# A change to a kernel

A Trainium2 kernel in raw Bass. Each change is traced through the code before it is run; then its result is given, and at the end why.

## The inputs

From the reference program:

~~~python
D_MODEL = 1024
BATCH = 1
SEQ = 256
DEPTH = 2
EPS = 1e-6
ROPE_THETA = 10000.0
D_FF = 2816
CONV_K = 4
BLOCK = 128
D_MIX = 2 * D_MODEL
SSD_WIDTH = D_MIX // 2
SSD_HEAD_DIM = 64
SSD_HEADS = SSD_WIDTH // SSD_HEAD_DIM
SSD_GROUPS = 2
SSD_STATE = 128
SSD_CONV_DIM = SSD_WIDTH + 2 * SSD_GROUPS * SSD_STATE
SSD_CHUNK = 128
ML_WIDTH = D_MIX - SSD_WIDTH
ML_HEADS = 4
ML_V_DIM = ML_WIDTH // ML_HEADS
ML_QK_DIM = ML_V_DIM // 2
ML_CHUNK = 128
HY_SPLITS = (SSD_WIDTH, SSD_CONV_DIM, SSD_HEADS, ML_HEADS * ML_QK_DIM, ML_HEADS * ML_QK_DIM,
             ML_WIDTH, ML_WIDTH, ML_HEADS, ML_HEADS)
HY_IN = sum(HY_SPLITS)
ATT_HEAD_DIM = 64
ATT_HEADS = D_MODEL // ATT_HEAD_DIM
IDX_HEADS = ATT_HEADS // 2
IDX_DIM = ATT_HEAD_DIM
TOPK_MAX = 256
SA_SPLITS = (ATT_HEADS * ATT_HEAD_DIM, ATT_HEAD_DIM, ATT_HEAD_DIM, IDX_HEADS * IDX_DIM, IDX_DIM, IDX_HEADS)
SA_IN = sum(SA_SPLITS)
N_EVEN = (DEPTH + 1) // 2
N_ODD = DEPTH // 2
GRID_W = 64
NA_HEADS = 8
NA_HEAD_DIM = 64
def setup_inputs(seed=0):
    out = dict(first_inputs(seed))
    for name, value in second_inputs(seed + 1).items():
        if name != "x":
            out[name + "_2"] = value
    return out
def setup_inputs(seed=0):
    import zlib
    import numpy as np
    out = dict(_drawn_inputs(seed))
    spreads = {}
    factors = {'hy_conv_b': 2.89,
     'hy_d_skip': 3.611,
     'hy_igate_bias': 64.0,
     'hy_mlstm_norm': 3.438,
     'sa_q_norm': 8.0,
     'sa_k_norm': 8.0,
     'na_q_norm_2': 8.0,
     'na_k_norm_2': 8.0,
     'na_rpb_2': 5.971,
     'gla_gf_up_2': 2.669,
     'gla_gf_bias_2': 22.546,
     'gla_gb_bias_2': 43.04,
     'gla_out_norm_2': 3.886,
     'mla_cq_norm_2': 8.0,
     'mla_ckv_norm_2': 8.0,
     'mla_q_norm_2': 8.0,
     'mla_k_norm_2': 8.0,
     'ffn2_norm_2': 2.696,
     'gla_gb_up_2': 8.0}
    for name, (base, spread) in spreads.items():
        noise = np.random.default_rng([zlib.crc32(name.encode()), seed]).standard_normal(out[name].shape)
        drawn = base * np.exp(spread * noise) if base else spread * noise
        out[name] = __import__('jax').numpy.asarray(drawn.astype(out[name].dtype))
    for name, factor in factors.items():
        out[name] = (out[name] * factor).astype(out[name].dtype)
    return out
~~~

## The kernel

This version passes the check below. Parts that the changes do not touch are left out, as marked.

~~~python
from contextlib import ExitStack
import concourse.bass as bass
import numpy as np
from concourse import mybir
F32 = mybir.dt.float32
F32R = mybir.dt.float32r
BF16 = mybir.dt.bfloat16
I32 = mybir.dt.int32
ALU = mybir.AluOpType
ACT = mybir.ActivationFunctionType
AX = mybir.AxisListType
P = 128
S = 256
TT = S // P
D = 1024
KD = D // P
# ... lines 17 to 21 left out
SLOTS = 4
LEAD = 3
SLOT = 2048
LOOP = 12
COLS = 256
CHUNKS = FF // COLS
SSD_W = 1024
SSD_H = 16
SSD_G = 2
# ... lines 31 to 34 left out
ML_H = 4
# ... lines 36 to 54 left out
GRID_W, WIN_R, WIN_C = 64, 8, 16
ROWS = S // GRID_W
NA_H = 8
RPB_R, RPB_C = 2 * WIN_R - 1, 2 * WIN_C - 1
GLA_H, GLA_DK, GLA_DV, GLA_C = 4, 64, 128, 64
MLA_H, MLA_NOPE, MLA_R, MLA_DV = 4, 128, 64, 128
MLA_QK = MLA_NOPE + MLA_R
Z_NQ, Z_NK, Z_NV = 0, 512, 1024
Z_GQ, Z_GK, Z_GV, Z_GR, Z_GL = 1536, 1792, 2048, 2560, 3072
Z_CQ, Z_CKV, Z_KR, Z_GT = 3104, 3360, 3616, 3680
Z_IN = Z_GT
Z_TILES = (12, 13, 14, 0, 1, 2, 3, 10, 11, 4, 5, 6, 7, 8, 9)
Z_W = [min(COLS, Z_IN - i * COLS) for i in Z_TILES]
G_FFN, G_MIX, G_FFN1, G_MIX2, G_FFN2 = 0, 32, 48, 64, 80
G_CW, G_CB, G_SSD, G_ML, G_GLA, G_CQ, G_CKV = 96, 144, 156, 164, 172, 174, 178
# ... lines 70 to 72 left out
R_GB, R_MQ, R_MK = 256, 768, 960
N_ROW = 1152
C_ID, C_CAUS_T, C_INV = 0, 128, 256
N_EARLY = 288
C_CAUS, C_WIN, C_LE, C_GT, C_GE, C_LT = 288, 800, 864, 992, 1120, 1248
# ... lines 78 to 98 left out
    for at, m in ((C_LE, i <= j), (C_GT, i > j), (C_GE, i >= j), (C_LT, i < j)):
        c[:, at:at + P] = same & m
    half = MLA_R // 2
# ... lines 102 to 110 left out
        self.at = {}
    def __call__(self, sem, n=1):
        self.at[sem.name] = self.at.get(sem.name, 0) + n
# ... lines 114 to 116 left out
        self.next, self.uses, self.filled = 0, [0] * 4, [0] * 4
    def take(self, by_piece=False):
        b = self.next
        self.next = (b + 1) % 4
        self.uses[b] += 1
        self.filled[b] += not by_piece
        return b
# ... lines 124 to 126 left out
        self.see, self.banks, self.piece = Tally(), Banks(), 0
    def link(self, ins):
        ins.then_inc(self.step, 1)
        self.e.wait_ge(self.step, self.see(self.step))
# ... lines 131 to 133 left out
def two_blocks(nc, A, out):
    with ExitStack() as ctx:
# ... lines 136 to 140 left out
        hT = sb("hT", [P, 2, KD, S], F32R)
# ... lines 142 to 152 left out
            cst = sb("cst", [P, ML_H, ML_VA], where=m)
        with ExitStack() as m:
# ... lines 155 to 161 stand in the diff
        heads_in = sb("heads_in", [SSD_H, 2])
        gate_bias = sb("gate_bias", [GATES, 1])
        zeros = sb("zeros", [P, P], BF16)
        ones = sb("ones", [SSD_H, P])
# ... lines 166 to 168 left out
        squares = sb("squares", [P, 2048])
        sums = silu_gate[:, 0, 0:S]
        one_col = sb("one_col", [P, 1])
        root_col = sb("root_col", [P, TT])
# ... lines 173 to 175 left out
        up_parts = squares[:, 1024:2048].rearrange("p (f s) -> p f s", s=S)
        stat = sb("stat", [P, 4, 32])
# ... lines 178 to 183 stand in the diff
        with ExitStack() as m:
            later_const = sb("later_const", [P, N_CONST - N_EARLY], where=m)
            rows = sb("rows", [P, N_ROW], where=m)
            gate_up = sb("gate_up", [16, 2, 256], where=m)
        ctx.enter_context(nc.sbuf_tensor("later_room", [P, TT * SSD_W + ML_H * S], F32))
# ... lines 189 to 217 left out
        with ExitStack() as m:
            soft = sb("soft", [P, 3, TT, S], where=m)
            soft_pT = sb("soft_pT", [P, 2, 512], where=m)
            soft_m = sb("soft_m", [P, 2, 2, TT], where=m)
# ... lines 222 to 240 left out
            mix = sb("mix", [P, TT, D], where=m)
            gt = sb("gt", [P, TT, D], where=m)
# ... lines 243 to 253 left out
            brT = gated[:, :, :, :].rearrange("p q a (k s) -> p q (a k) s", s=S)
# ... lines 255 to 258 left out
            k_turned = gt[:, 0, 768:896].rearrange("p (a c) -> p a c", a=TT)
            k_squares = mix[:, 0, :]
# ... lines 261 to 275 stand in the diff
        full = [sem(f"bank_full{i}") for i in range(4)]
        taken = [sem(f"bank_taken{i}") for i in range(4)]
        piece_done = sem("piece_done")
# ... lines 279 to 283 left out
        na_score, na_biased, na_max, na_exp, na_norm = (
            sem("na_score_full"), sem("na_biased"), sem("na_max_ready"), sem("na_exp_ready"), sem("na_norm_ready"))
        na_flip, na_flipped, na_value, na_hi, na_lo = (
            sem("na_flip_full"), sem("na_flipped"), sem("na_value_full"), sem("na_out_hi"), sem("na_out_lo"))
        na_src, mla_src, c_squares, c_roots = sem("na_src"), sem("mla_src"), sem("c_squares"), sem("c_roots")
        gl_in, gl_log, gl_decays = sem("gl_in"), sem("gl_log"), sem("gl_decays")
        gla_ke, gla_qk, gla_state, go_ready, gr_ready = (
            sem("gla_ke"), sem("gla_qk"), sem("gla_state"), sem("go_ready"), sem("gr_ready"))
        gt_free, mla_max, mla_norm = sem("gt_free"), sem("mla_max"), sem("mla_norm")
# ... lines 293 to 298 left out
        acc_full, acc_taken = sem("acc_full"), sem("acc_taken")
        x_ready, hT_hi, hT_ready = sem("x_ready"), sem("hT_hi"), sem("hT_ready")
        x_squares, sums_ready, sums_full = sem("x_squares"), sem("sums_ready"), sem("sums_full")
        root_col_ready, root_row_full, root_row_ready = sem("root_col_ready"), sem("root_row_full"), sem("root_row_ready")
        gate_scaled, gate_out, up_out = sem("gate_scaled"), sem("gate_out"), sem("up_out")
        mix_ready = sem("mix_ready")
# ... lines 305 to 312 left out
        norm_src, squares_ready = sem("norm_src"), sem("squares_ready")
# ... lines 314 to 319 left out
        ident = const[:, C_ID:C_ID + P]
# ... lines 321 to 325 left out
        def bank_of(b):
            return bank[:, b, :]
        def halves(b, w=COLS):
            return bank[:, b, :].rearrange("p (a c) -> p a c", a=2)[:, :, 0:w]
        def acc2():
            return acc[:, :, :].rearrange("p (a b) c -> p a (b c)", a=TT)
# ... lines 332 to 339 left out
        def claim(t, by_piece=False):
            b = t.banks.take(by_piece)
            if t.banks.uses[b] > 1:
                t.e.wait_ge(taken[b], t.banks.uses[b] - 1)
            return b
        def filled(t):
            b = t.banks.take()
            t.e.wait_ge(full[b], t.banks.filled[b])
            return b
        def load(t, src, i=None):
# ... lines 350 to 365 left out
        def split_hi(t, n, i=None):
            if n < len(PIECES):
                size = PIECES[n]
                t.e.wait_ge(raw_in[n % SLOTS], later(16 * (n // SLOTS + 1), i, 16 * LOOP // SLOTS))
                t.e.activation(part_hi[:, n % SLOTS, 0:size], raw[:, n % SLOTS, 0:size], ACT.Copy).then_inc(hi_ready, 1)
        def split_lo(t, n, i=None):
            if n < len(PIECES):
                size = PIECES[n]
                t.e.wait_ge(hi_ready, later(n + 1, i, LOOP))
                t.e.tensor_tensor(part_lo[:, n % SLOTS, 0:size], raw[:, n % SLOTS, 0:size],
                                  part_hi[:, n % SLOTS, 0:size].bitcast(F32), ALU.subtract).then_inc(lo_ready, 1)
        def next_hi(t):
            t.piece += 1
            split_hi(t, t.piece - 1 + LEAD)
        def next_lo(t):
            t.piece += 1
            split_lo(t, t.piece - 1 + LEAD)
        def through(t):
            return SLOTS + t.piece
        def arrived(t, i=None, n=None):
            if n is None:
                n = t.piece
                t.piece += 1
            t.e.wait_ge(lo_ready, later(n + 1, i, LOOP))
            return n % SLOTS
        def slot_cols(s, part, w=COLS):
            return parts[part][:, s, 0:KD * w].rearrange("p (k c) -> p k c", k=KD)
        def slot_rows(s, part, n=D):
            return parts[part][:, s, 0:2 * n].rearrange("p (k c) -> p k c", k=2)
        PASSES = ((0, 0), (0, 1), (1, 0))
# ... lines 396 to 429 left out
        def down_tile(pe, rows_hl, moving, d, first, last):
            for g, w in PASSES:
                mm = pe.matmul(acc[:, d // 2, (d % 2) * S:(d % 2 + 1) * S], rows_hl(w)[:, d * P:(d + 1) * P], moving(g),
                               start=(first and d % 2 == 0 and g + w == 0), stop=(last and g == 1),
                               skip_group_check=True)
            return mm
# ... lines 436 to 539 left out
        def acc_is_free(t):
            t.e.wait_ge(acc_taken, 4 * t.acc_uses)
            t.e.wait_ge(root_row_ready, t.roots)
            t.acc_uses += 1
# ... lines 544 to 618 left out
        def rms_scalar(t, src, n, d):
            act = t.e
            act.wait_ge(norm_src, t.see(norm_src))
            sq = squares[:, 0:n * d]
            if len(src.shape) == 3:
                sq = sq.rearrange("p (n d) -> p n d", n=n)
            else:
                sq = sq.rearrange("p (a n d) -> p a n d", a=TT, d=d)
            act.activation(sq, src, ACT.Square).then_inc(squares_ready, 1)
            t.see(squares_ready)
        def root_vector(t, total, d, last_factor=False):
# ... lines 630 to 646 left out
            if last_factor:
# ... lines 648 to 657 stand in the diff
            y = root_vector(t, stat[:, 0, 0:n], d)
# ... lines 659 to 667 stand in the diff
                yb = y.rearrange("p (a n) -> p a n", a=TT).unsqueeze(3).to_broadcast([P, TT, n // TT, d])
            t.link(dve.tensor_tensor(src, src, yb, ALU.mult))
        def flip_tensor(t, src, n, rows_out=P, order=None):
# ... lines 671 to 698 left out
        def flip_scalar(t, dst, n, scale=None, rows_out=P):
# ... lines 700 to 710 left out
        def flip_vector(t, dst, n, scale=None, rows_out=P):
# ... lines 712 to 715 left out
        def split_flip_scalar(t, dst, n, scale=None):
# ... lines 717 to 724 left out
        def split_flip_vector(t, dst, n, scale=None, signal=True):
# ... lines 726 to 738 left out
        def project_tensor(t, widths, feature_major=False, hT_k=None, root=False):
# ... lines 740 to 762 left out
        def project_scalar(t, dsts, func=ACT.Copy):
            for dst in dsts:
                b = t.banks.take(by_piece=True)
                next_hi(t)
                t.e.wait_ge(piece_done, through(t))
                for a in range(TT):
                    ins = t.e.activation(dst[:, a, :], halves(b, dst.shape[-1])[:, a, :], func,
                                         scale=root_col[:, a:a + 1])
                ins.then_inc(taken[b], 1)
        def project_vector(t, n):
            for _ in range(n):
                t.banks.take(by_piece=True)
                next_lo(t)
# ... lines 776 to 779 left out
        def project_rows_vector(t, dsts, scale=1.0):
# ... lines 781 to 787 left out
        def down_tensor(t, actT, n, hT_k=None):
            pe = t.e
            acc_is_free(t)
            for k0 in range(0, n, 2):
                s = arrived(t)
                for d in range(KD):
                    for k in (k0, k0 + 1):
                        if hT_k and d == 0:
                            hT_k(k)
                        mm = down_tile(pe, lambda w: slot_rows(s, w)[:, k - k0, :], lambda g: actT[:, g, k, :], d, k == 0,
                                       k == n - 1)
                    if k0 == n - 2 and d in (1, 3, 5):
                        mm.then_inc(acc_full, 1)
                mm.then_inc(piece_done, 1)
# ... lines 802 to 829 left out
        def out_piece(t, actT, k0, first=False, last=False):
# ... lines 831 to 841 left out
            def evicted(b):
                return taken[b], t.banks.uses[b]
# ... lines 844 to 1154 left out
            def evicted(b):
                return taken[b], t.banks.uses[b]
# ... lines 1157 to 1247 left out
            def take():
                b = t.banks.take()
                return evicted(b)
# ... lines 1251 to 1461 left out
        def head_views(ap, at, heads, d=64):
            v = ap[:, :, at:at + heads * d].rearrange("p a (h d) -> p a h d", d=d)
            return v
# ... lines 1465 to 1468 left out
        def flip_scaled_scalar(t, dst, n, scale=1.0):
# ... lines 1470 to 1640 left out
        def evicted(t, b):
            return taken[b], t.banks.uses[b]
        def flip_banks(t, src, n, rows_out=P, order=None):
# ... lines 1644 to 1653 left out
        def gate_scalar(t, n):
            act = t.e
            b = t.banks.take(by_piece=True)
            next_hi(t)
            if n in (4, 8):
                act.wait_ge(gt_free, t.see(gt_free))
            act.wait_ge(piece_done, through(t))
            c = n % 4 * COLS
            for a in range(TT):
                ins = act.activation(gt[:, a, c:c + COLS], halves(b)[:, a, :], ACT.Tanh, scale=root_half[:, a:a + 1])
            ins.then_inc(taken[b], 1)
        def branch_tensor(t, k0):
            pe = t.e
            if k0 == 0:
                acc_is_free(t)
            s = arrived(t)
            for a in range(TT):
                for k in (k0, k0 + 1):
                    for g, w in PASSES:
                        for n in range(2):
                            mm = pe.matmul(acc[:, 2 * a + n, :], brT[:, g, k, a * P:(a + 1) * P],
                                           slot_rows(s, w)[:, k - k0, n * 512:(n + 1) * 512],
                                           start=(k == 0 and g + w == 0), stop=(k == 3 and g == 1))
# ... lines 1677 to 1682 stand in the diff
                if a == 0:
# ... lines 1684 to 1733 stand in the diff
                            mm = pe.matmul(bank[:, b, j * S + a * P:j * S + (a + 1) * P], gg[:, d, a, j * P:(j + 1) * P],
                                           late(incl, P), start=True, stop=True)
                    mm.then_inc(full[b], 1)
                    b = claim(t)
                    for a in range(TT):
# ... lines 1739 to 1748 stand in the diff
                        pe.wait_ge(na_biased, base + i - 1)
# ... lines 1750 to 1755 left out
                if 0 <= h < NA_H:
# ... lines 1757 to 1762 stand in the diff
                            mm = pe.transpose(acc[:, 2, o:o + P], soft[:, h % 3, a, st * P:(st + 1) * P], reverse)
                    mm.then_inc(na_flip, 1)
                h = i - 3
                if h >= 0:
                    pe.wait_ge(na_flipped, base + h + 1)
                    if h > 1:
                        pe.wait_ge(na_lo, base + h - 1)
                    r = lo(h)
                    for st in range(TT):
                        mm = pe.matmul(acc[r:r + 64, 3, 0:S], z[:, st, Z_NV + h * 64:Z_NV + (h + 1) * 64],
# ... lines 1773 to 1802 stand in the diff
                        .then_inc(taken[b], 1)
# ... lines 1804 to 1818 stand in the diff
                    act.wait_ge(na_flip, base + h + 1)
                    act.activation(soft_pT[:, h % 2, :], acc[:, 2, :], ACT.Copy).then_inc(na_flipped, 1)
                h = i - 3
                if h >= 0:
# ... lines 1823 to 1858 stand in the diff
                    dve.scalar_tensor_tensor(s, acc[:, i % 2, :].rearrange("p (a c) -> p a c", a=TT), 0.125,
# ... lines 1860 to 1865 stand in the diff
                    t.link(dve.reciprocal(soft_r[:, h % 2, :], soft_m[:, h % 2, 1, :]))
                    for a in range(TT):
                        ins = dve.tensor_scalar(soft[:, h % 3, a, :], soft[:, h % 3, a, :],
# ... lines 1869 to 1880 stand in the diff
            for b in range(4):
                dve.wait_ge(*evicted(t, b))
# ... lines 1883 to 1945 left out
        def gla_scalar(t, l):
# ... lines 1947 to 1953 left out
            for parity in range(2):
                b = filled(t)
                act.activation(go[:, :, parity::2, :].rearrange("p a j v -> p j a v"),
                               bank_of(b).rearrange("p (j a v) -> p j a v", j=2, a=TT), ACT.Copy).then_inc(taken[b], 1)
            act.wait_ge(*evicted(t, b))
# ... lines 1959 to 1963 left out
        def gla_vector(t, l):
# ... lines 1965 to 1971 stand in the diff
                    dve.wait_ge(full[of_half[j]], filled_to[2 * d + j])
# ... lines 1973 to 1985 left out
                dve.wait_ge(*evicted(t, of_half[c % 2]))
                dve.sem_inc(taken[of_half[1 - c % 2]], 1)
            masks = late(C_LE, 2 * P).rearrange("p (d n) -> p d n", d=2)
            for h in range(GLA_H):
                b = filled(t)
                dve.tensor_tensor(am[:, :, :, :], bank_of(b).rearrange("p (d a n) -> p d a n", d=2, a=TT),
                                  masks.unsqueeze(2).to_broadcast([P, 2, TT, P]), ALU.mult).then_inc(taken[b], 1)
# ... lines 1993 to 1999 stand in the diff
                dve.wait_ge(*b)
            y = mean_root_vector(t, TT * GLA_H, P, lambda: project_vector(t, 1))
            dve.wait_ge(gr_ready, t.see(gr_ready))
# ... lines 2003 to 2011 left out
        def mla_tensor(t, l, go_made):
# ... lines 2013 to 2020 left out
            for i in range(MLA_H + 3):
# ... lines 2022 to 2042 left out
                if h >= 0:
# ... lines 2044 to 2048 left out
                    mm.then_inc(full[b], 1)
                    values.append(evicted(t, b))
# ... lines 2051 to 2057 stand in the diff
                if i in (0, 1):
                    next_hi(t)
                if 2 <= i <= 5:
                    gate_scalar(t, 6 + i)
            for i in range(MLA_H + 3):
                if i < MLA_H:
                    b = filled(t)
                    act.wait_ge(mla_max, MLA_H * l + i + 1)
                    for a in range(TT):
                        ins = act.activation(soft[:, i % 3, a, :], bank[:, b, a * S:(a + 1) * S], ACT.Exp,
                                             bias=soft_m[:, i % 2, 0, a:a + 1], accum_out=soft_m[:, i % 2, 1, a:a + 1],
                                             scale=mla_scale[:, a * MLA_H + i:a * MLA_H + i + 1])
# ... lines 2070 to 2072 left out
                if 0 <= h < MLA_H:
                    b = filled(t)
                    act.activation(soft_pT[:, h % 2, :], bank_of(b), ACT.Copy).then_inc(taken[b], 1)
                h = i - 3
# ... lines 2077 to 2083 stand in the diff
            exps = []
            def fill(i):
# ... lines 2086 to 2091 left out
            for i in range(MLA_H + 3):
# ... lines 2093 to 2110 left out
                if h >= 0:
                    b = filled(t)
                    dve.wait_ge(flip_hi, t.see(flip_hi))
# ... lines 2114 to 2121 stand in the diff
            all_taken(t)
# ... lines 2123 to 2129 stand in the diff
                for c in range(n):
                    b = claim(t, by_piece=(c == n - 1))
                    for a in range(TT):
                        for k in range(2):
                            for p, q in PASSES:
                                mm = pe.matmul(bank[:, b, a * 256:(a + 1) * 256], brT[:, p, 2 * i + k, a * P:(a + 1) * P],
# ... lines 2136 to 2168 stand in the diff
                project_scalar(t, [z[:, :, i * COLS:i * COLS + w] for i, w in zip(Z_TILES[lo:hi], Z_W[lo:hi])])
            def written(n=1):
                act.wait_ge(*evicted(t, (t.banks.next - n) % 4))
# ... lines 2172 to 2176 left out
            for i in range(2):
                for a in range(TT):
                    o = 2 * i + a
                    ins = act.activation(squares[:, o * 256:(o + 1) * 256], z[:, a, Z_CQ + i * 256:Z_CQ + (i + 1) * 256],
                                         ACT.Square, accum_out=stat[:, 0, 24 + o:25 + o])
# ... lines 2182 to 2187 stand in the diff
            for i, n in enumerate((3, 4)):
                for c in range(n):
                    if c == n - 1:
                        b = t.banks.take(by_piece=True)
                        next_hi(t)
                        act.wait_ge(piece_done, through(t))
# ... lines 2194 to 2204 left out
            act.wait_ge(norm_src, t.see(norm_src))
            act.activation(squares[:, 0:TT * MLA_H * MLA_QK], lq[:, :, :].rearrange("p a c -> p (a c)"), ACT.Square)
            act.activation(k_squares, lk[:, :, :, :].rearrange("p a h d -> p (a h d)"), ACT.Square)
            for a in range(TT):
                ins = act.activation(kr[:, a, 0:64], z[:, a, Z_KR:Z_KR + 64], ACT.Square,
                                     accum_out=stat[:, 0, 28 + a:29 + a])
# ... lines 2211 to 2233 stand in the diff
        def c_gain(l, k):
            at = (G_CQ if k < 2 else G_CKV) + 2 * l + k % 2
            return gain[:, at:at + 1]
        def triple_vector(t, l):
# ... lines 2238 to 2244 left out
            root_vector(t, stat[:, 0, 24:28], 256)
# ... lines 2246 to 2257 stand in the diff
            for at, table in zip((R_MQ, R_MK), tables):
# ... lines 2259 to 2299 left out
            dve.tensor_tensor(kr[:, :, :].rearrange("p a (h d) -> p a h d", h=MLA_H),
# ... lines 2301 to 2324 stand in the diff
                                         ALU.mult, ALU.subtract).then_inc(taken[b], 1)
# ... lines 2326 to 2358 left out
        at = 0
# ... lines 2360 to 2364 left out
        at = 0
# ... lines 2366 to 2564 left out
~~~

## The check

Each version is built for the chip and then run in the instruction-level simulator with its race detector on. The run must end, and the outputs must be finite and agree with the reference within bounds. A version can fail by a data race, a semaphore race, a deadlock, NaN or inf, wrong values, a read of memory that it has not written, or a refusal by the build. The simulator fills memory that was never written with NaN and refuses most reads of bytes that still belong to an earlier tile.

## Change 1, to the kernel above

~~~diff
--- before.py
+++ after.py
@@ -155,7 +155,7 @@
             gain_rows = sb("gain_rows", [P, 2, P], where=m)
             rope_t = sb("rope_t", [P, 3, TT * 32], where=m)
             w_gates = sb("w_gates", [P, KD, GATES], where=m)
-        ctx.enter_context(nc.sbuf_tensor("gated_room", [P, 2048], F32))
+        gated_room = ctx.enter_context(nc.sbuf_tensor("gated_room", [P, 2048], F32))
         const = sb("const", [P, N_EARLY])
         gain = sb("gain", [P, N_GA + N_GB])
         d_skip = sb("d_skip", [P, SSD_H])
@@ -178,6 +178,8 @@
         x_tok = squares[:, :].rearrange("p (a d) -> p a d", a=TT)
         gdec = sb("gdec", [P, 2, 2, 4])
         heads4 = sb("heads4", [ML_H, 1])
+        acc = ctx.enter_context(nc.psum_tensor("acc", [P, 4, 512], F32))
+        bank = ctx.enter_context(nc.psum_tensor("bank", [P, 4, 512], F32))
         with ExitStack() as m:
             xs = sb("xs", [P, TT, SSD_W], where=m)
             mk = sb("mk", [P, ML_H, S], where=m)
@@ -261,15 +263,14 @@
             na_qT = mix[:, 1, :].rearrange("p (k s) -> p k s", s=S)
             na_kT = silu_gate[:, :, :].rearrange("p a (k s) -> p (a k) s", s=S)
             gg = z[:, :, 0:512].rearrange("p a (d n) -> p d a n", d=2)
-            ge = z[:, :, 512:1024].rearrange("p a (d n) -> p d a n", d=2)
+            ge = gated_room[:, 1024:2048].rearrange("p (d a n) -> p d a n", d=2, a=TT)
+            g_raw = acc[:, 2:4, :].rearrange("p d (a n) -> p d a n", a=TT)
             ke = mix[:, 0, :].rearrange("p (d a n) -> p d a n", d=2, a=TT)
             gst = soft[:, :, :, :].rearrange("p n a s -> p (n a s)").rearrange("p (d j n v) -> p d j n v", d=2, j=2, n=3)
             am = squares[:, 0:512].rearrange("p (d a n) -> p d a n", d=2, a=TT)
-            glT = squares[0:16, 512:1024].rearrange("p (d s) -> p d s", d=2)
+            glT = mix[0:16, 1, 0:512].rearrange("p (d s) -> p d s", d=2)
             gqT, gkT = (squares[:, n:n + 512].rearrange("p (j s) -> p j s", j=2) for n in (1024, 1536))
             a_in = squares[:, 1024:2048].rearrange("p (h a n) -> p h a n", h=GLA_H, a=TT)
-        acc = ctx.enter_context(nc.psum_tensor("acc", [P, 4, 512], F32))
-        bank = ctx.enter_context(nc.psum_tensor("bank", [P, 4, 512], F32))
         raw_in = [sem(f"raw_in{i}") for i in range(SLOTS)]
         hi_ready, lo_ready = sem("hi_ready"), sem("lo_ready")
         flip_hi = sem("flip_hi")
@@ -648,10 +649,13 @@
                 return y, w
             t.link(dve.tensor_tensor(y, y, w, ALU.mult))
             return y
-        def mean_root_vector(t, n, d, behind_sum=None):
+        def squares_wanted(t):
+            t.e.sem_inc(norm_src, 1)
+            t.see(norm_src)
+        def mean_root_vector(t, n, d, behind_sum=None, wanted=False):
             dve = t.e
-            dve.sem_inc(norm_src, 1)
-            t.see(norm_src)
+            if not wanted:
+                squares_wanted(t)
             dve.wait_ge(squares_ready, t.see(squares_ready))
             t.link(dve.tensor_reduce(stat[:, 0, 0:n], squares[:, 0:n * d].rearrange("p (n d) -> p n d", n=n), AX.X,
                                      ALU.add))
@@ -659,9 +663,9 @@
             if behind_sum:
                 behind_sum()
             return y
-        def rms_vector(t, src, n, d, behind_sum=None):
+        def rms_vector(t, src, n, d, behind_sum=None, wanted=False):
             dve = t.e
-            y = mean_root_vector(t, n, d, behind_sum)
+            y = mean_root_vector(t, n, d, behind_sum, wanted)
             if len(src.shape) == 3:
                 yb = y.unsqueeze(2).to_broadcast([P, n, d])
             else:
@@ -1677,6 +1681,21 @@
                 if k0 and a == 0:
                     mm.then_inc(acc_full, 1)
             mm.then_inc(piece_done, 1)
+        def branch_halves_tensor(t, k0):
+            pe = t.e
+            if k0 == 0:
+                acc_is_free(t)
+            s = arrived(t)
+            for n in range(2):
+                for a in range(TT):
+                    for k in (k0, k0 + 1):
+                        for g, w in PASSES:
+                            mm = pe.matmul(acc[:, 2 * n + a, :], brT[:, g, k, a * P:(a + 1) * P],
+                                           slot_rows(s, w)[:, k - k0, n * 512:(n + 1) * 512],
+                                           start=(k == 0 and g + w == 0), stop=(k == 3 and g == 1))
+                if k0 and n == 0:
+                    mm.then_inc(acc_full, 1)
+            mm.then_inc(piece_done, 1)
         def combine(t, n):
             dve = t.e
             for a in range(TT):
@@ -1684,50 +1703,40 @@
                     dve.wait_ge(acc_full, t.see(acc_full))
                 else:
                     dve.wait_ge(piece_done, through(t))
-                for h in range(2 if n == 2 and a else 1):
-                    w = D // 2 if n == 2 and a else D
-                    c = slice(h * w, (h + 1) * w)
-                    dst = gt if n else mix
-                    t.link(dve.scalar_tensor_tensor(dst[:, a, c], gt[:, a, c], 1.0, acc2()[:, a, c], ALU.add, ALU.mult))
-                    if n:
-                        ins = dve.tensor_tensor(mix[:, a, c], mix[:, a, c], gt[:, a, c], ALU.add)
-                        if n == 2 and a:
-                            ins.then_inc(mix_ready, 1)
-                        else:
-                            t.link(ins)
+                dst = gt if n else mix
+                t.link(dve.scalar_tensor_tensor(dst[:, a, :], gt[:, a, :], 1.0, acc2()[:, a, :], ALU.add, ALU.mult))
+                if n:
+                    t.link(dve.tensor_tensor(mix[:, a, :], mix[:, a, :], gt[:, a, :], ALU.add))
             dve.sem_inc(acc_taken, 4)
             t.see(acc_taken, 4)
-            if n < 2:
-                dve.sem_inc(gt_free, 1)
+            dve.sem_inc(gt_free, 1)
+        def combine_half(t, n):
+            dve = t.e
+            if n == 0:
+                dve.wait_ge(acc_full, t.see(acc_full))
+            else:
+                dve.wait_ge(piece_done, through(t))
+            c = slice(n * 512, (n + 1) * 512)
+            for a in range(TT):
+                t.link(dve.scalar_tensor_tensor(gt[:, a, c], gt[:, a, c], 1.0, acc[:, 2 * n + a, :], ALU.add, ALU.mult))
+                ins = dve.tensor_tensor(mix[:, a, c], mix[:, a, c], gt[:, a, c], ALU.add)
+                if a:
+                    ins.then_inc(mix_ready, 1)
+                else:
+                    t.link(ins)
+            dve.sem_inc(acc_taken, 2)
+            t.see(acc_taken, 2)
         def na_tensor(t, l):
             pe = t.e
             base = NA_H * l
             lo = lambda h: 64 * (h % 2)
             state = {}
             def fill(i):
-                if i == 1:
-                    b = claim(t)
-                    for d in range(2):
-                        for a in range(TT):
-                            mm = pe.transpose(bank[0:16, b, d * S + a * P:d * S + (a + 1) * P],
-                                              z[:, a, Z_GL + 16 * d:Z_GL + 16 * d + 16], ident)
-                    mm.then_inc(full[b], 1)
-                    state["low"] = evicted(t, b)
-                if i == 2:
-                    pe.wait_ge(*state["low"])
-                    for d in range(2):
-                        b = claim(t)
-                        for a in range(TT):
-                            mm = pe.matmul(bank[:, b, a * 256:(a + 1) * 256], glT[:, d, a * P:(a + 1) * P],
-                                           gate_up[:, d, :], start=True, stop=True)
-                        mm.then_inc(full[b], 1)
                 if i == 4:
                     flip_banks(t, lambda k, a: z[:, a, Z_GQ + k * P:Z_GQ + (k + 1) * P], 2)
                     flip_banks(t, lambda k, a: z[:, a, Z_GK + k * P:Z_GK + (k + 1) * P], 2)
-                if i in (7, 8):
-                    d, incl, rest = ((0, C_LE, C_GT), (1, C_GE, C_LT))[i - 7]
-                    if d == 0:
-                        pe.wait_ge(gl_decays, t.see(gl_decays))
+                if i in (8, 9):
+                    d, incl, rest = ((0, C_LE, C_GT), (1, C_GE, C_LT))[i - 8]
                     b = claim(t)
                     for j in range(2):
                         for a in range(TT):
@@ -1739,10 +1748,8 @@
                         mm = pe.matmul(bank[:, b, a * 256:(a + 1) * 256], late(rest, P), gg[:, d, a, :],
                                        start=True, stop=True)
                     mm.then_inc(full[b], 1)
-                if i in NA_GATES:
+                if i in NA_PIECES:
                     project_tensor(t, [COLS])
-            pe.wait_ge(acc_taken, 4 * t.acc_uses)
-            pe.wait_ge(root_row_ready, t.roots)
             for i in range(NA_H + 3):
                 if i < NA_H:
                     if i > 1:
@@ -1757,6 +1764,8 @@
                     pe.wait_ge(na_norm, base + h + 1)
                     if h:
                         pe.wait_ge(na_flipped, base + h)
+                    else:
+                        pe.wait_ge(gl_decays, t.see(gl_decays))
                     for st in range(TT):
                         for a in range(TT):
                             o = st * S + a * P
@@ -1773,30 +1782,22 @@
                                        soft_pT[:, h % 2, st * S:(st + 1) * S], start=(st == 0), stop=(st == TT - 1),
                                        skip_group_check=True)
                     mm.then_inc(na_value, 1)
+            project_tensor(t, [COLS])
             pe.wait_ge(na_lo, base + NA_H)
             branch_tensor(t, 0)
-        NA_GATES = (1, 3, 5, 9)
+        NA_PIECES = (1, 3, 5, 7)
         def na_scalar(t, l):
             act = t.e
             base = NA_H * l
             tau = 1.0 / 16.0
             def fill(i):
-                if i == 1:
-                    b = filled(t)
-                    act.activation(glT[:, :, :], bank[0:16, b, :].rearrange("p (d s) -> p d s", d=2), ACT.Copy)\
-                        .then_inc(taken[b], 1)
-                if i == 2:
-                    t.banks.take(), t.banks.take()
                 if i == 4:
                     b = filled(t)
                     act.activation(gqT[:, :, :], bank_of(b).rearrange("p (j s) -> p j s", j=2), ACT.Copy,
                                    scale=float(GLA_DK) ** -0.5).then_inc(taken[b], 1)
                     t.banks.take()
-                    act.wait_ge(gl_in, t.see(gl_in))
-                    t.link(act.activation(ge[:, :, :, :], ge[:, :, :, :], ACT.Exp))
-                    act.activation(ge[:, :, :, :], ge[:, :, :, :], ACT.Ln, bias=1.0).then_inc(gl_log, 1)
-                if i in (7, 8):
-                    d = i - 7
+                if i in (8, 9):
+                    d = i - 8
                     b = filled(t)
                     act.activation(ep[:, d, :, :], bank_of(b).rearrange("p (j s) -> p j s", j=2), ACT.Exp, scale=tau)
                     act.activation(em[:, d, :, :], bank_of(b).rearrange("p (j s) -> p j s", j=2), ACT.Exp, scale=-tau)\
@@ -1804,15 +1805,20 @@
                     b = filled(t)
                     act.activation(ke[:, d, :, :], bank_of(b).rearrange("p (a n) -> p a n", a=TT), ACT.Exp, scale=tau)\
                         .then_inc(taken[b], 1)
-                if i in NA_GATES:
-                    gate_scalar(t, NA_GATES.index(i))
+                if i == 1:
+                    project_scalar(t, [z[:, :, Z_TILES[14] * COLS:Z_TILES[14] * COLS + Z_W[14]]])
+                elif i in NA_PIECES:
+                    gate_scalar(t, NA_PIECES.index(i) - 1)
+            def exponential(i):
+                act.wait_ge(na_max, base + i + 1)
+                for a in range(TT):
+                    ins = act.activation(soft[:, i % 3, a, :], soft[:, i % 3, a, :], ACT.Exp,
+                                         bias=soft_m[:, i % 2, 0, a:a + 1], accum_out=soft_m[:, i % 2, 1, a:a + 1])
+                ins.then_inc(na_exp, 1)
             for i in range(NA_H + 3):
-                if i < NA_H:
-                    act.wait_ge(na_max, base + i + 1)
-                    for a in range(TT):
-                        ins = act.activation(soft[:, i % 3, a, :], soft[:, i % 3, a, :], ACT.Exp,
-                                             bias=soft_m[:, i % 2, 0, a:a + 1], accum_out=soft_m[:, i % 2, 1, a:a + 1])
-                    ins.then_inc(na_exp, 1)
+                early = i == 0 or i in NA_PIECES
+                if early:
+                    exponential(i)
                 fill(i)
                 h = i - 2
                 if 0 <= h < NA_H:
@@ -1823,36 +1829,23 @@
                     act.wait_ge(na_value, base + h + 1)
                     r = 64 * (h % 2)
                     act.activation(brT[r:r + 64, 0, h // 2, :], acc[r:r + 64, 3, 0:S], ACT.Copy).then_inc(na_hi, 1)
+                if i < NA_H and not early:
+                    exponential(i)
+            gate_scalar(t, 3)
             next_hi(t)
         def na_vector(t, l):
             dve = t.e
             base = NA_H * l
-            g3, e3 = z[:, :, 0:512], z[:, :, 512:1024]
             def fill(i):
-                if i == 1:
-                    t.banks.take()
-                if i == 2:
-                    for d in range(2):
-                        b = filled(t)
-                        bias = rows[:, R_GB + d * 256:R_GB + (d + 1) * 256]
-                        dve.tensor_tensor(gg[:, d, :, :], bank_of(b).rearrange("p (a n) -> p a n", a=TT),
-                                          bias.unsqueeze(1).to_broadcast([P, TT, 256]), ALU.add).then_inc(taken[b], 1)
-                        dve.wait_ge(taken[b], t.banks.uses[b])
-                    dve.scalar_tensor_tensor(e3, g3, -1.0, g3, ALU.mult, ALU.min).then_inc(gl_in, 1)
                 if i == 4:
                     t.banks.take()
                     b = filled(t)
                     dve.tensor_copy(gkT[:, :, :], bank_of(b).rearrange("p (j s) -> p j s", j=2)).then_inc(taken[b], 1)
-                if i == 5:
-                    dve.wait_ge(gl_log, t.see(gl_log))
-                    dve.scalar_tensor_tensor(g3, g3, 0.0, e3, ALU.min, ALU.subtract).then_inc(gl_decays, 1)
-                if i in (7, 8):
+                if i in (8, 9):
                     t.banks.take(), t.banks.take()
-                if i in NA_GATES:
+                if i in NA_PIECES:
                     project_vector(t, 1)
-                if i == 9:
-                    grow(t)
-            for i in range(NA_H + 3):
+            for i in range(NA_H + 4):
                 if i < NA_H:
                     dve.wait_ge(na_score, base + i + 1)
                     s = soft[:, i % 3, :, :]
@@ -1860,6 +1853,12 @@
                                              na_bias[:, i, :, :], ALU.mult, ALU.add).then_inc(na_biased, 1)
                     dve.wait_ge(na_biased, base + i + 1)
                     dve.tensor_reduce(soft_m[:, i % 2, 0, :], s, AX.X, ALU.max, negate=True).then_inc(na_max, 1)
+                h = i - 4
+                if h >= 0:
+                    dve.wait_ge(na_hi, base + h + 1)
+                    r = 64 * (h % 2)
+                    dve.tensor_tensor(brT[r:r + 64, 1, h // 2, :], acc[r:r + 64, 3, 0:S],
+                                      brT[r:r + 64, 0, h // 2, :].bitcast(F32), ALU.subtract).then_inc(na_lo, 1)
                 h = i - 1
                 if 0 <= h < NA_H:
                     dve.wait_ge(na_exp, base + h + 1)
@@ -1869,12 +1868,8 @@
                                                 soft_r[:, h % 2, a:a + 1], None, ALU.mult)
                     ins.then_inc(na_norm, 1)
                 fill(i)
-                h = i - 3
-                if h >= 0:
-                    dve.wait_ge(na_hi, base + h + 1)
-                    r = 64 * (h % 2)
-                    dve.tensor_tensor(brT[r:r + 64, 1, h // 2, :], acc[r:r + 64, 3, 0:S],
-                                      brT[r:r + 64, 0, h // 2, :].bitcast(F32), ALU.subtract).then_inc(na_lo, 1)
+            grow(t)
+            project_vector(t, 1)
             next_lo(t)
         def grow(t):
             dve = t.e
@@ -1965,7 +1960,6 @@
             dve = t.e
             updates = [t.banks.take() for _ in range(4)]
             filled_to = [t.banks.filled[b] for b in updates]
-            next_lo(t)
             for d in range(2):
                 of_half = updates[2 * d:2 * d + 2]
                 for j in range(2):
@@ -1993,7 +1987,9 @@
                 dve.wait_ge(*evicted(t, b))
                 t.link(dve.tensor_tensor(a_in[:, h, :, :], am[:, 0, :, :], am[:, 1, :, :], ALU.add))
             dve.sem_inc(gla_state, 1)
+            t.piece += 1
             combine(t, 0)
+            split_lo(t, t.piece - 1 + LEAD)
             project_vector(t, 1)
             outs = [evicted(t, t.banks.take()) for _ in range(2)]
             for b in outs:
@@ -2051,7 +2047,7 @@
             for k0 in (0, 2):
                 pe.wait_ge(*values[k0])
                 pe.wait_ge(*values[k0 + 1])
-                branch_tensor(t, k0)
+                branch_halves_tensor(t, k0)
         def mla_scalar(t, l):
             act = t.e
             def fill(i):
@@ -2077,7 +2073,6 @@
                 if h >= 0:
                     b = filled(t)
                     act.activation(brT[:, 0, h, :], bank[:, b, 0:S], ACT.Copy).then_inc(flip_hi, 1)
-            next_hi(t)
             next_hi(t)
         def mla_vector(t, l):
             dve = t.e
@@ -2114,8 +2109,6 @@
                     dve.tensor_tensor(brT[:, 1, h, :], bank[:, b, 0:S], brT[:, 0, h, :].bitcast(F32), ALU.subtract)\
                         .then_inc(taken[b], 1)
             next_lo(t)
-            next_lo(t)
-            combine(t, 2)
         def triple_tensor(t, l):
             pe = t.e
             pe.wait_ge(later_in, later_loaded(l))
@@ -2123,7 +2116,24 @@
             project_tensor(t, Z_W[0:5], hT_k=hT_waits(t), root=True)
             pe.wait_ge(*evicted(t, (t.banks.next - 3) % 4))
             c_made = flip_banks(t, lambda k, a: z[:, a, Z_CQ + k * P:Z_CQ + (k + 1) * P], 4)
+            b = claim(t)
+            for d in range(2):
+                for a in range(TT):
+                    mm = pe.transpose(bank[0:16, b, d * S + a * P:d * S + (a + 1) * P],
+                                      z[:, a, Z_GL + 16 * d:Z_GL + 16 * d + 16], ident)
+            mm.then_inc(full[b], 1)
+            low_made = evicted(t, b)
             project_tensor(t, Z_W[5:6])
+            pe.wait_ge(*low_made)
+            pe.wait_ge(acc_taken, 4 * t.acc_uses)
+            pe.wait_ge(root_row_ready, t.roots)
+            for d in range(2):
+                for a in range(TT):
+                    pe.matmul(acc[:, 2 + d, a * 256:(a + 1) * 256], glT[:, d, a * P:(a + 1) * P], gate_up[:, d, :],
+                              start=True, stop=False)
+                    mm = pe.matmul(acc[:, 2 + d, a * 256:(a + 1) * 256], ones[0:1, :],
+                                   rows[0:1, R_GB + d * 256:R_GB + (d + 1) * 256], start=False, stop=True)
+            mm.then_inc(gl_in, 1)
             for i, n in enumerate((3, 4)):
                 s = arrived(t)
                 pe.wait_ge(*c_made[i])
@@ -2136,33 +2146,52 @@
                                                slot_rows(s, q, n * 256)[:, k, c * 256:(c + 1) * 256],
                                                start=(k == 0 and p + q == 0), stop=(k == 1 and p == 1))
                     mm.then_inc(piece_done if c == n - 1 else full[b], 1)
-            project_tensor(t, Z_W[6:10])
+            project_tensor(t, Z_W[6:11])
             pe.wait_ge(mla_src, t.see(mla_src))
             flip_banks(t, lambda h, a: lq[:, a, h * MLA_QK:h * MLA_QK + P], 4)
             flip_banks(t, lambda h, a: lk[:, a, h, :], 4)
             flip_banks(t, lambda k, a: qr[:, a, k * P:(k + 1) * P], 2)
             flip_banks(t, lambda k, a: kr[:, a, k * P:(k + 1) * P], 2)
-            project_tensor(t, Z_W[10:12])
+            project_tensor(t, Z_W[11:13])
             pe.wait_ge(na_src, t.see(na_src))
             flip_banks(t, lambda k, a: z[:, a, Z_NQ + k * P:Z_NQ + (k + 1) * P], 4, order=reverse)
             n_made = flip_banks(t, lambda k, a: z[:, a, Z_NK + k * P:Z_NK + (k + 1) * P], 4)
-            project_tensor(t, Z_W[12:15])
+            project_tensor(t, Z_W[13:14])
             for b in n_made:
                 pe.wait_ge(*b)
             na_tensor(t, l)
             mla_tensor(t, l, gla_tensor(t, l))
             banks = []
+            def flip_mix(half):
+                pe.wait_ge(mix_ready, t.see(mix_ready))
+                for k0 in (4 * half, 4 * half + 2):
+                    b = claim(t)
+                    for k in (k0, k0 + 1):
+                        for a in range(TT):
+                            mm = pe.transpose(bank[:, b, (k - k0) * S + a * P:(k - k0) * S + (a + 1) * P],
+                                              mix[:, a, k * P:(k + 1) * P], ident)
+                    mm.then_inc(full[b], 1)
+                    banks.append(evicted(t, b))
+            flip_mix(0)
             for k0 in range(0, KD, 2):
-                if k0 % 4 == 0:
-                    pe.wait_ge(mix_ready, t.see(mix_ready))
-                b = claim(t)
-                for k in (k0, k0 + 1):
-                    for a in range(TT):
-                        mm = pe.transpose(bank[:, b, (k - k0) * S + a * P:(k - k0) * S + (a + 1) * P],
-                                          mix[:, a, k * P:(k + 1) * P], ident)
-                mm.then_inc(full[b], 1)
-                banks.append(evicted(t, b))
-            down_tensor(t, hT, KD, lambda k: pe.wait_ge(*banks[k // 2]))
+                s = arrived(t)
+                for d in range(KD):
+                    if k0 == 0 and d == 0:
+                        pe.wait_ge(acc_taken, 4 * t.acc_uses - 2)
+                        pe.wait_ge(root_row_ready, t.roots)
+                    if k0 == 0 and d == 4:
+                        pe.wait_ge(acc_taken, 4 * t.acc_uses)
+                        t.acc_uses += 1
+                    for k in (k0, k0 + 1):
+                        if d == 0:
+                            pe.wait_ge(*banks[k // 2])
+                        mm = down_tile(pe, lambda w: slot_rows(s, w)[:, k - k0, :], lambda g: hT[:, g, k, :], d, k == 0,
+                                       k == KD - 1)
+                    if k0 == KD - 2 and d in (1, 3, 5):
+                        mm.then_inc(acc_full, 1)
+                mm.then_inc(piece_done, 1)
+                if k0 == 0:
+                    flip_mix(1)
         def triple_scalar(t, l):
             act = t.e
             def project(lo, hi):
@@ -2182,6 +2211,9 @@
             ins.then_inc(c_squares, 1)
             project(3, 5)
             split_flip_scalar(t, brT, 4, lambda k: c_gain(l, k))
+            b = filled(t)
+            act.activation(glT[:, :, :], bank[0:16, b, :].rearrange("p (d s) -> p d s", d=2), ACT.Copy)\
+                .then_inc(taken[b], 1)
             project(5, 6)
             rms_scalar(t, head_views(z, Z_NQ, NA_H, 64), TT * NA_H, 64)
             act.wait_ge(c_roots, t.see(c_roots))
@@ -2211,23 +2243,35 @@
             ins.then_inc(squares_ready, 1)
             t.see(squares_ready)
             project(7, 8)
-            rms_scalar(t, head_views(z, Z_NK, NA_H, 64), TT * NA_H, 64)
-            project(8, 9)
-            written()
-            act.activation(z[:, :, Z_GR:Z_GR + 512], z[:, :, Z_GR:Z_GR + 512], ACT.Silu).then_inc(gr_ready, 1)
-            project(9, 10)
+            act.wait_ge(gl_in, t.see(gl_in))
+            t.link(act.activation(ge[:, :, :, :], g_raw, ACT.Abs))
+            t.link(act.activation(ge[:, :, :, :], ge[:, :, :, :], ACT.Exp, scale=-1.0))
+            act.activation(ge[:, :, :, :], ge[:, :, :, :], ACT.Ln, bias=1.0).then_inc(gl_log, 1)
+            project(8, 10)
+            b = t.banks.take(by_piece=True)
+            t.piece += 1
+            act.wait_ge(piece_done, through(t))
+            for a in range(TT):
+                o = Z_TILES[10] * COLS
+                ins = act.activation(z[:, a, o:o + COLS], halves(b)[:, a, :], ACT.Copy, scale=root_col[:, a:a + 1])
+            ins.then_inc(taken[b], 1)
             flip_out(t, lqT, 4, gain[:, G_MQ + l:G_MQ + l + 1], P, 0)
             flip_out(t, lkT, 4, gain[:, G_MK + l:G_MK + l + 1], P, 0)
             flip_out(t, lqrT, 2, None, P, 0)
             t.banks.take()
-            project(10, 12)
+            rms_scalar(t, head_views(z, Z_NK, NA_H, 64), TT * NA_H, 64)
+            split_hi(t, t.piece - 1 + LEAD)
+            act.activation(z[:, :, Z_GR:Z_GR + 512], z[:, :, Z_GR:Z_GR + 512], ACT.Silu).then_inc(gr_ready, 1)
+            project(11, 13)
             flip_out(t, na_qT, 4, gain[:, G_NQ + l:G_NQ + l + 1], P, 0)
             flip_out(t, na_kT, 4, gain[:, G_NK + l:G_NK + l + 1], P, 0)
-            project(12, 15)
+            project(13, 14)
             na_scalar(t, l)
             gla_scalar(t, l)
             mla_scalar(t, l)
             for k0 in range(0, KD, 2):
+                if k0 == 4:
+                    next_hi(t)
                 b = filled(t)
                 act.activation(hT[:, 0, k0:k0 + 2, :], halves(b), ACT.Copy, scale=0.5).then_inc(flip_hi, 1)
             down_scalar(t, KD, to_x=True)
@@ -2246,12 +2290,13 @@
             dve.sem_inc(c_roots, 1)
             project_vector(t, 2)
             split_flip_vector(t, brT, 4, lambda k: c_gain(l, k), signal=False)
+            t.banks.take()
             project_vector(t, 1)
-            def norm_heads(at, banks):
+            def norm_heads(at, banks, wanted=False):
                 for b in banks:
                     dve.wait_ge(*b)
                 v = head_views(z, at, NA_H, 64)
-                rms_vector(t, v, TT * NA_H, 64)
+                rms_vector(t, v, TT * NA_H, 64, wanted=wanted)
             tables = [gt[:, n, 512:768].rearrange("p (n a c) -> p n a c", n=4, a=TT) for n in range(2)]
             cos = late(C_COS, 64).rearrange("p (a c) -> p a c", a=TT)
             sin = late(C_SIN, 64).rearrange("p (a c) -> p a c", a=TT)
@@ -2301,24 +2346,37 @@
                               k_turned.unsqueeze(2).to_broadcast([P, TT, MLA_H, 64]),
                               ky.to_broadcast([P, TT, MLA_H, 64]), ALU.mult).then_inc(mla_src, 1)
             dve.wait_ge(mla_src, t.see(mla_src))
-            norm_heads(Z_NK, [k_made])
-            dve.sem_inc(na_src, 1)
+            squares_wanted(t)
             project_vector(t, 2)
+            t.banks.take()
             flip_out(t, lqT, 4, gain[:, G_MQ + l:G_MQ + l + 1], P, 1)
             flip_out(t, lkT, 4, gain[:, G_MK + l:G_MK + l + 1], P, 1)
             t.banks.take()
             b = filled(t)
             dve.tensor_copy(lkrT[:, :, :], halves(b)).then_inc(taken[b], 1)
+            norm_heads(Z_NK, [k_made], wanted=True)
+            dve.sem_inc(na_src, 1)
+            next_lo(t)
             project_vector(t, 2)
             flip_out(t, na_qT, 4, gain[:, G_NQ + l:G_NQ + l + 1], P, 1)
             flip_out(t, na_kT, 4, gain[:, G_NK + l:G_NK + l + 1], P, 1)
-            project_vector(t, 3)
+            dve.wait_ge(gl_log, t.see(gl_log))
+            for d in range(2):
+                ins = dve.scalar_tensor_tensor(gg[:, d, :, :], g_raw[:, d, :, :], 0.0, ge[:, d, :, :], ALU.min,
+                                               ALU.subtract)
+            ins.then_inc(gl_decays, 1)
+            project_vector(t, 1)
             t.see(root_row_ready)
             dve.wait_ge(bias_ready, l + 1)
             na_vector(t, l)
             gla_vector(t, l)
             mla_vector(t, l)
+            t.piece += 1
+            combine_half(t, 0)
             for k0 in range(0, KD, 2):
+                if k0 == 4:
+                    combine_half(t, 1)
+                    split_lo(t, t.piece - 1 + LEAD)
                 b = filled(t)
                 dve.wait_ge(flip_hi, t.see(flip_hi))
                 dve.scalar_tensor_tensor(hT[:, 1, k0:k0 + 2, :], halves(b), 0.5, hT[:, 0, k0:k0 + 2, :].bitcast(F32),
~~~

### Trace

1. Hunks in order.
 - `gated_room` gets a name; `acc` and `bank` are allocated earlier.
 - `ge` moves to `gated_room[:, 1024:2048]`, `g_raw` is acc banks 2 and 3, and `glT` moves to `mix[0:16, 1, 0:512]`.
 - `squares_wanted` and `wanted` split off the `norm_src` increment.
 - New `branch_halves_tensor` and `combine_half`; `combine` loses n == 2.
 - The attention loops lose the gate-low work. Z tile 14 moves in, decays move to i = 8, 9, exponentials for even i > 0 move late, and low parts go to h = i-4.
 - `grow` moves after the loop. One `split_lo` in `gla_vector` is delayed.
 - `triple_*`: low-rank gate matmuls into acc, project ranges 6:11, 11:13, 13:14, a delayed split at index 10, and a half-by-half mix flip inside the down loop.

2. Who owns `ge`? `brT` has 2*4*256 = 2048 floats over `gated`, whose size matches the room, so `ge` is likely its low part. The low part is last read by the c matmuls. ACT writes `ge` after `project(7, 8)`, which waits on `piece_done` of a piece that PE handles after those matmuls. The next `brT` low write is DVE's `na_lo` instruction, which waits `na_hi`, behind PE's wait for the `gl_decays` that DVE's own `ge` read increments. Closed.

3. `glT` in mix row 1 shares bytes with `na_qT`. ACT writes it, PE waits `low_made` and reads it. `na_qT` is written after `full` of much later flips, so PE has finished. The placement of `lq` and `lk` is left out, but their evictions follow c matmuls issued after the `glT` matmuls.

4. PSUM bits: for each bank 2+d, a=0 does start=True then start=False on columns 0:256. Then a=1 start clears the bank's bits, as the Trainium skill's PSUM page states, but a=0's sum is already complete and its data stay. The a=1 bias matmul adds where a=1 just set bits. K is 16 and then 1, both operands starting at partition 0. `rows[0:1]` and `gate_up` are read after `later_in`. The loader is left out, but `rows` and `gate_up` share that late room.

5. Is acc 2/3 overwritten before its readers finish? Readers are ACT Abs (after `gl_in`) and DVE `scalar_tensor_tensor` (after `gl_log`), which increments `gl_decays`. PE writes acc 2 first at h = 0 behind `pe.wait_ge(gl_decays, ...)`, and acc 3 later. Scores touch acc 0 and 1, whose acc_taken wait moved earlier on the same PE stream. The value min(g,0) - ln(1+exp(-|g|)) equals the old one. The DVE instruction has one PSUM input, as the rule allows.

6. `gg` overwrites z 0:512, the NQ columns. DVE has by then waited for a `full` of the NK flips, behind the NQ transposes on PE. Closed.

7. Bank takes. PE: 5, 2 flips, 1 low, 1, c (3+4), 5, 2+2+1+1, 2, 2+2, 1. ACT adds `filled` before `project(5, 6)` and a manual take for index 10. DVE adds a take before `project_vector(t, 1)` and one after `project_vector(t, 2)`. Indices 11, 12 and 13 match on all three. Inside attention: tile 14, gate 0, q, k, gate 1, gate 2, four decay banks, gate 3; same on all three.

8. Pieces: DVE splits for indices 8, 9, then 10 by `next_lo`, 11, 12, 13, then 14 and gates 0-2, gate 3, then branch 0. At index 10 the split for index 13 is delayed past the flips. PE needs only 11 and 12 before the NQ flips, both already split. ACT reaches `split_hi` after `norm_src`, which DVE raised before its flips, and DVE's `next_lo` follows. No cycle.

9. Silu over z GR lost `written()`. Does ACT read its own index 8 write with no wait? Index 8 at bank b, 9 at b+1, 10 at b+2, first lq flip b+3, second lq flip b. PE claims that bank only after `taken`, and ACT then waits for the lk flip's `full`. Ordered. The NK squares use squares 0:1024, whose MLA sum DVE finished before `squares_wanted`.

10. Attention loop.
 - i=0: exp 0 early. DVE i=1 norms h=0.
 - i=2: PE flips h=0 after norm 1; ACT copies it, then exp 2. DVE i=3 norms h=2 after that.
 - i=4: PE flips h=2 (norm 3, DVE i=3); value h=1 needs flipped 2 (ACT i=3). ACT copies, then exp 4. DVE i=4 takes low h=0 after `na_hi` 1 (ACT i=3) and norms h=3 from early exp 3.
 - i=5: PE value h=2 waits `na_lo` 1, given by DVE i=4.
 - i=6: value h=3 waits `na_lo` 2 from DVE i=5, needing `na_hi` 2 from ACT i=4.
 - The end: DVE runs i=11 for h=7, and PE waits `na_lo` 8 afterwards.
 No cycle.

11. Slots in that loop: DVE writes soft[i%3] after score i, issued behind PE flip h=i-3. DVE rewrites soft_m[i%2] after its norm at i-1 saw exp i-2. The acc 3 half is rewritten only after `na_lo` of h-2. ACT reading h+1 and DVE reading h use different 64-partition halves, so different quadrants.

12. `grow` waits all four banks. The four last takes are now exactly the decay banks, all released by ACT. The rest of `grow` is left out, and it only runs later. `gt` of gate 3 before `combine(t, 0)`: the fourth update bank reuses gate 3's bank, so PE waited its `taken` and DVE waits that `full`.

13. Delayed `split_lo` in `gla_vector`: `t.piece` is advanced first, so `through(t)` in `combine` is unchanged. Branch piece m+1 was split long before, and m+4 is not needed for it.

14. Halves: `branch_halves_tensor` writes bank 2n+a, and `combine_half(n)` reads 2n+a. `acc_full` rises once at k0=2, n=0, and is seen once. PE then writes banks 2, 3 while DVE reads 0, 1. `acc_taken` gains 2+2. With U uses, down d=0 waits 4U-2 and touches banks 0, 1; d=4 waits 4U and touches 2, 3. Both waits match. `mix_ready` rises once per half, with the a=0 add linked earlier.

15. Deadlock at the tail? PE D0 needs banks[0] (flip_mix(0), ACT hi, DVE lo), then 4U from `combine_half(t, 1)`, which DVE reaches after two evictions already supplied. Then flip_mix(1) fills banks[2], banks[3] before k0=4 and 6. D0 and D1 were split earlier; D2's hi comes at ACT k0==4 and its lo after `combine_half(t, 1)`, neither needing PE past flip_mix(0). The slot it overwrites was C0's. The loader's wait is left out, and this hi split now comes later than it did.

16. No fault was found. The riskiest new access is `g_raw` in acc banks 2/3 living across the MLA flips, closed by `pe.wait_ge(gl_decays, t.see(gl_decays))` at h = 0. Residual risk lies in left-out lines: the placement of `lq`/`lk`, the timing of root_row_ready and bank-relative waits. The forecast is a pass.

Verdict before the run: it passes the check (chance of passing: 80 in 100).

### Result

The version deadlocked.

~~~text
DeadlockException: Deadlock detected!
simulate(): machine quiescent with 55 timeline(s) still parked — deadlock:
  core 0 I-15698: parked on SemWait { wait: SyncWait { sync_type: semaphore, id: 111, ant_name: Some("bank_taken0"), wait_mode: sem_ge_imm, wait_value: Some(30), wait_reg: None }, receive_overhead_ns: 29 }
  core 0 I-1
~~~

## Trying a fix

The message, cut after its first line, shows a wait for `bank_taken0` to reach 30, a bank that is never released. Step 7 matches the takes by number but not by kind. For Z tile index 10, `project_tensor` signals `piece_done`, and ACT rightly calls `take(by_piece=True)`. DVE's new plain `t.banks.take()` also raises `filled[b]`, so its next `filled(t)` on that bank asks `full[b]` for a fill that never comes. The order is index 10, two lq flips, two lk flips: the second lk flip is four takes later, on the same bank. DVE likely evicts it in `flip_out`, so it stalls there and PE's claim four takes on, for index 12, parks. The repair must keep the take and leave `filled` alone, in DVE's own line. The other added plain take is for the low transposes, which do raise `full`, and is right.

~~~diff
--- before.py
+++ after.py
@@ -2349,5 +2349,5 @@
             squares_wanted(t)
             project_vector(t, 2)
-            t.banks.take()
+            t.banks.take(by_piece=True)
             flip_out(t, lqT, 4, gain[:, G_MQ + l:G_MQ + l + 1], P, 1)
             flip_out(t, lkT, 4, gain[:, G_MK + l:G_MK + l + 1], P, 1)
~~~

With `by_piece=True`, DVE's `uses` and `next` advance as before while `filled` agrees with the increments PE gives `full`, so the lk eviction proceeds and PE gets its bank back. No semaphore, space or instruction is added. The risk is a second fault that the stall hid: a race on the moved `ge`, `glT` or `g_raw`, or in the reordered attention and the half-by-half tail. The printed waits there appear closed, so a pass is likelier than not. Chance of passing: 72 in 100.

The patched version passed the check.

The run confirms the cause: with one argument changed the version passes, though the patched version was not run on a chip. The patch cures the fault. It corrects DVE's count, adds no order, and gives up neither an overlap nor a part of the change. That DVE stalls at the second lkT bank rests on the left-out body of `flip_out`, as "likely" marks. The body of `project_tensor` is left out too; that PE announces index 10 by `piece_done` is read from ACT's printed `act.wait_ge(piece_done, through(t))`. The message is cut after its first parked wait, which names neither the engine nor the tile, so that this wait is PE's claim for index 12 is inferred. The printed lines show no other take to mend.

## Why change 1 failed

The rule is in the kernel's own `take`: `self.filled[b] += not by_piece`. A fill that PE announces by `piece_done` must be taken with `by_piece=True` by every engine that later waits on `full` of that bank. Before the change DVE passed index 10 through `project_vector`, whose `t.banks.take(by_piece=True)` kept the count right.

A chip would hang too: the Trainium skill's page "Debugging Trainium Hangs" lists unsatisfiable semaphore waits as a cause of hangs (not run).

The trace in hindsight. Step 7 went wrong. It compared how many banks each engine takes, noting only that DVE adds a take "one after `project_vector(t, 2)`", and assumed that any take is equivalent.

The diff itself prints both sides: ACT's index 10 uses `t.banks.take(by_piece=True)`, and DVE's uses `t.banks.take()`. Step 7 called ACT's line "a manual take" and dropped the argument. For the low-rank gate, PE ends the fill with `mm.then_inc(full[b], 1)`, so a plain take fits. Asking the same of index 10 would have exposed the excess wait.

Step 8 found no cycle by following the pieces and `norm_src` only; its "DVE's `next_lo` follows" assumes that DVE gets past its flips. Step 16's "No fault was found" falls with step 7, and the fault lay in a printed line, not in the left-out lines where step 16 put the residual risk.

To carry over. When a change makes an engine skip a shared bank by hand, compare the skip's flag with the semaphore the producer increments for that fill (`piece_done` or `full[b]`), and with the other consumer's take, as well as the number of takes.
